# A change to a kernel

A Trainium2 kernel in Tile. Each change is traced through the code before it is run; then its result is given, and at the end why.

## The inputs

From the reference program:

~~~python
D_MODEL = 1024
BATCH = 1
SEQ = 256
DEPTH = 1
GRID_W = 64
DA_HEADS = 4
DA_HEAD_DIM = 64
DA_V_DIM = 2 * DA_HEAD_DIM
DA_WIDTH = DA_HEADS * DA_V_DIM
Q_BLOCK = 128
ROPE_THETA = 10000.0
NA_HEADS = 8
NA_HEAD_DIM = 64
NA_WIDTH = NA_HEADS * NA_HEAD_DIM
NA_KH_MAX = 8
NA_KW = 16
N_BRANCHES = 2
IN_COLS = 3 * DA_WIDTH + 3 * NA_WIDTH + N_BRANCHES * D_MODEL
IN_SPLITS = (DA_WIDTH, 2 * DA_WIDTH, 3 * DA_WIDTH,
             3 * DA_WIDTH + NA_WIDTH, 3 * DA_WIDTH + 2 * NA_WIDTH,
             3 * DA_WIDTH + 3 * NA_WIDTH)
N_EXPERTS = 32
TOP_K = 4
D_EXPERT = 1024
SWIGLU_ALPHA = 1.702
SWIGLU_LIMIT = 7.0
MOE_BLOCK = 256
LN_EPS = 1e-5
RMS_EPS = 1e-5
DEEPNORM_ALPHA = (2 * DEPTH) ** 0.25
DEEPNORM_BETA = (8 * DEPTH) ** -0.25
kernel_name = "hybrid_diffattn_natten_moe_deepnorm"
_drawn_inputs = setup_inputs
def setup_inputs(seed: int = 0) -> dict:
    key = jax.random.key(seed)
    ks = jax.random.split(key, 24)
    L = DEPTH
    f32 = jnp.float32
    def nrm(k, shape, s):
        return jax.random.normal(k, shape, f32) * s
    col_scale = jnp.concatenate([
        jnp.ones((2 * DA_WIDTH,), f32), jnp.full((DA_WIDTH,), DEEPNORM_BETA, f32),
        jnp.ones((2 * NA_WIDTH,), f32), jnp.full((NA_WIDTH,), DEEPNORM_BETA, f32),
        jnp.ones((N_BRANCHES * D_MODEL,), f32)])
    return {
        "x": nrm(ks[0], (BATCH, SEQ, D_MODEL), 1.0),
        "w_in": nrm(ks[1], (L, D_MODEL, IN_COLS), D_MODEL ** -0.5) * col_scale,
        "b_in": nrm(ks[2], (L, IN_COLS), 0.02),
        "lambda_q1": nrm(ks[3], (L, DA_HEAD_DIM), 0.1),
        "lambda_k1": nrm(ks[4], (L, DA_HEAD_DIM), 0.1),
        "lambda_q2": nrm(ks[5], (L, DA_HEAD_DIM), 0.1),
        "lambda_k2": nrm(ks[6], (L, DA_HEAD_DIM), 0.1),
        "subln_g": 1.0 + nrm(ks[7], (L, DA_V_DIM), 0.02),
        "rpb": nrm(ks[8], (L, NA_HEADS, 2 * NA_KH_MAX - 1, 2 * NA_KW - 1), 0.02),
        "w_branch_da": nrm(ks[9], (L, DA_WIDTH, D_MODEL), DA_WIDTH ** -0.5),
        "w_branch_na": nrm(ks[10], (L, NA_WIDTH, D_MODEL), NA_WIDTH ** -0.5),
        "w_out": nrm(ks[11], (L, D_MODEL, D_MODEL), D_MODEL ** -0.5) * DEEPNORM_BETA,
        "ln1_g": 1.0 + nrm(ks[12], (L, D_MODEL), 0.02),
        "ln1_b": nrm(ks[13], (L, D_MODEL), 0.02),
        "w_router": nrm(ks[14], (L, D_MODEL, N_EXPERTS), D_MODEL ** -0.5),
        "b_router": nrm(ks[15], (L, N_EXPERTS), 0.01),
        "w_mlp1": nrm(ks[16], (L, N_EXPERTS, D_MODEL, 2 * D_EXPERT), D_MODEL ** -0.5),
        "b_mlp1": nrm(ks[17], (L, N_EXPERTS, 2 * D_EXPERT), 0.02),
        "w_mlp2": nrm(ks[18], (L, N_EXPERTS, D_EXPERT, D_MODEL), D_EXPERT ** -0.5) * DEEPNORM_BETA,
        "b_mlp2": nrm(ks[19], (L, N_EXPERTS, D_MODEL), 0.02),
        "ln2_g": 1.0 + nrm(ks[20], (L, D_MODEL), 0.02),
        "ln2_b": nrm(ks[21], (L, D_MODEL), 0.02),
    }
def setup_inputs(seed=0):
    import zlib
    import numpy as np
    out = dict(_drawn_inputs(seed))
    spreads = {}
    factors = {'lambda_q1': 4.462,
     'lambda_k1': 3.372,
     'lambda_q2': 47.733,
     'subln_g': 4.156,
     'rpb': 48.772,
     'b_router': 3.014,
     'b_mlp1': 8.0,
     'b_mlp2': 6.504,
     'ln2_g': 8.718,
     'ln2_b': 8.107}
    for name, (base, spread) in spreads.items():
        noise = np.random.default_rng([zlib.crc32(name.encode()), seed]).standard_normal(out[name].shape)
        drawn = base * np.exp(spread * noise) if base else spread * noise
        out[name] = __import__('jax').numpy.asarray(drawn.astype(out[name].dtype))
    for name, factor in factors.items():
        out[name] = (out[name] * factor).astype(out[name].dtype)
    return out
~~~

## The kernel

This version passes the check below. Parts that the changes do not touch are left out, as marked.

~~~python
import math
from contextlib import ExitStack
import concourse.bass as bass
import concourse.tile as tile
from concourse import mybir
from concourse._compat import with_exitstack
from concourse.masks import make_identity
F32 = mybir.dt.float32
F32R = mybir.dt.float32r
I32 = mybir.dt.int32
AF = mybir.ActivationFunctionType
ALU = mybir.AluOpType
AX = mybir.AxisListType
T = 256
D = 1024
NE = 32
CAP = 64
RING = 11
SPL = 4
AHEAD = (4, 7)
ALPHA = 2.0 ** 0.25
LN_EPS = 1e-5
LAM_INIT = 0.8 - 0.6 * math.exp(-0.3 * 0)
LIMIT = 7.0
SIG = 1.702
NEG = -1.0e30
@with_exitstack
def block_kernel(ctx: ExitStack, tc: tile.TileContext, x, xT, w_in, cols_in, b_v, lam_v,
                 rpbx, w_da, w_na, w_out, ln1_g, ln1_b, w_router, b_router,
                 w1, b1, w2, b2, ln2_g, ln2_b, consts, out):
    nc = tc.nc
    keep = ctx.enter_context(tc.tile_pool(name="keep", bufs=1))
    ringp = ctx.enter_context(tc.tile_pool(name="ring", bufs=RING))
    splp = ctx.enter_context(tc.tile_pool(name="spl", bufs=SPL))
    big = ctx.enter_context(tc.tile_pool(name="big", bufs=1))
    pp = ctx.enter_context(tc.tile_pool(name="pp", bufs=1, space=bass.MemoryType.PSUM))
    def act(o, i, f=AF.Copy, **kw):
        return nc.scalar.activation(o, i, f, **kw)
    def tt(o, a, b, op):
        return nc.vector.tensor_tensor(out=o, in0=a, in1=b, op=op)
    def bc(src, parts=128):
        n = src.shape[-1]
        return bass.AP(tensor=src.tensor, offset=src.offset, ap=[[0, parts], [1, n]])
# ... lines 44 to 53 left out
    N1 = len(chunks)
    def m1c(e, c):
        return w1[e, c * 128:(c + 1) * 128, :].rearrange("(k p) c -> p k c", p=128), 1
    def m2c(e, c):
        return w2[e, c * 256:(c + 1) * 256, :].rearrange("(p k) c -> p k c", p=128), 2
    seq = []
    for e in range(NE + 1):
        if e < NE:
            seq += [("m1", e, c) for c in range(8)]
        if e:
            seq += [("m2", e - 1, c) for c in range(4)]
    for kind, e, c in seq:
        chunks.append((m1c if kind == "m1" else m2c)(e, c))
    NCH = len(chunks)
    ring = {}
    EXTRA = tuple(N1 + j for j in AHEAD)
    queue = [i for i in range(NCH) if i not in EXTRA]
    home = {}
    def spl_tile():
        return splp.tile([128, 2048], F32, name="ring2", tag="sp")
    def an_tile():
        return big.tile([128, 2048], F32, name="ring3", tag="an")
    def ring_tile():
        return ringp.tile([128, 2048], F32, name="ring")
    def feed(where=ring_tile, i=None, eng=nc.sync):
        if i is None:
            if not queue:
                return
            i = queue.pop(0)
        src, k = chunks[i]
        t = where()
        v = t.rearrange("p (k c) -> p k c", k=k)
        if i == 0:
            for j in range(4):
                eng.dma_start(v[:, j], src[:, j])
                load_x(j)
        elif i < 3:
            for j in range(2):
                eng.dma_start(v[:, 2 * j:2 * j + 2], src[:, 2 * j:2 * j + 2])
        else:
            eng.dma_start(v, src)
        ring[i] = t
        home[i] = where
    def refill(i):
        if i not in EXTRA:
            feed(home[i])
    parts = {}
    def split_tile():
        t = splp.tile([128, 2, 1024], F32R, name="sp", tag="sp")
        return t[:, 0], t[:, 1]
    def split(i):
        if i < N1 and (i, 0) not in parts:
            for u in range(2):
                s = ring[i][:, u * 1024:(u + 1) * 1024]
                ws = split_tile()
                act(ws[0], s)
                tt(ws[1], s, ws[0].bitcast(F32), ALU.subtract)
                k = chunks[i][1] // 2
                parts[i, u] = [w.rearrange("p (k c) -> p k c", k=k) for w in ws]
    def wsplit(i):
        k = chunks[i][1] // 2
        p = [parts.pop((i, u)) for u in range(2)]
        return [lambda r, cols=slice(None), n=n: p[r // k][n][:, r % k, cols] for n in range(2)]
    ident = keep.tile([128, 128], F32, name="ident")
    lstrict = keep.tile([128, 128], F32, name="lstrict")
    ones = keep.tile([128, 128], F32, name="ones")
    eps = keep.tile([128, 1], F32, name="eps")
    warm = keep.tile([128, 1], F32, name="warm")
    maskM = keep.tile([128, 2, NE], F32, name="maskM")
    gates = keep.tile([128, 2, NE], F32, name="gates")
    posm = keep.tile([128, 2, NE], F32, name="posm")
    most = keep.tile([1, 1], I32, name="most")
    wr = keep.tile([128, 8, NE], F32, name="wr")
    br = keep.tile([NE, 2], F32, name="br")
# ... lines 128 to 133 left out
    def preload(f, after):
        act(warm[0:1], after, f, scale=0.0, bias=eps[0:1])
    after = {}
    def at(key, f, *a):
        after.setdefault(key, []).append((f, a))
    def run_after(key):
        for f, a in after.pop(key, ()):
            f(*a)
    p1_scope = ctx.enter_context(ExitStack())
    p1 = p1_scope.enter_context(tc.tile_pool(name="p1", bufs=1))
    xTt = big.tile([128, 8, T], F32, name="xTt", tag="an")
    col = keep.tile([128, 57], F32, name="col")
    binT, gcol, g1col, b1col = col[:, 0:40], col[:, 40:41], col[:, 41:49], col[:, 49:57]
    cst = p1.tile([128, 2 * T + 64], F32, name="cst")
    cs = cst[:, 0:2 * T].rearrange("p (a t) -> p a t", a=2)
    msk = cst[:, 2 * T:]
    lamt = p1.tile([128, 4, 64], F32, name="lamt")
    def load_x(q):
        nc.sync.dma_start(xTt[:, 2 * q:2 * q + 2],
                          xT[256 * q:256 * q + 256, :].rearrange("(k p) t -> p k t", p=128))
    p = pp.tile([128, 512], F32, name="tp", bufs=1)
    for j in range(10):
        nc.tensor.matmul(p[:, 0:128], lhsT=ones, rhs=ones, start=True, stop=True)
    bv = [p1.tile([128, 1, 512], F32, name="bv", tag="nb", bufs=3) for j in range(2)]
# ... lines 158 to 166 left out
    XH = big.tile([128, 8, T], F32R, name="XH", tag="xh")
    XL = big.tile([128, 8, T], F32R, name="XL", tag="xl")
# ... lines 169 to 178 left out
    nlam = p1.tile([128, 1], F32, name="nlam")
    lt = p1.tile([128, 2, 64], F32, name="lt")
    ls = p1.tile([128, 2], F32, name="ls")
    def neg_lam():
        tt(lt[:, 0], lamt[:, 0], lamt[:, 1], ALU.mult)
        tt(lt[:, 1], lamt[:, 2], lamt[:, 3], ALU.mult)
        nc.vector.tensor_reduce(out=ls, in_=lt, axis=AX.X, op=ALU.add)
        act(ls, ls, AF.Exp)
        tt(nlam, ls[:, 1:2], ls[:, 0:1], ALU.subtract)
        nc.vector.tensor_scalar(nlam, nlam, -LAM_INIT, None, op0=ALU.add)
        nc.vector.tensor_scalar(gcol, gcol, 1.0 - LAM_INIT, None, op0=ALU.mult)
    qk_da = big.tile([128, 8, T], F32, name="qk_da", tag="qkd")
    qk_na = big.tile([128, 8, T], F32, name="qk_na", tag="qkn")
    vt = [big.tile([128, 2, 512], F32, name=f"v{j}") for j in range(2)]
    pj = {}
    def proj_t(i):
        g, s = divmod(i, 2)
        wh, wl = wsplit(i)
        if s == 0:
            pj[g] = pp.tile([128, 4, T], F32, name="pj", bufs=2)
        for k in range(4):
            kk = s * 4 + k
            for c in range(4):
                cc = slice(c * 128, (c + 1) * 128)
                for j, (a, b) in enumerate(((wh, XH), (wl, XH), (wh, XL))):
                    nc.tensor.matmul(pj[g][:, c], lhsT=a(k, cc), rhs=b[:, kk],
                                     start=(kk == 0 and j == 0 and c % 2 == 0),
                                     stop=(kk == 7 and j == 2), skip_group_check=True)
    def proj_v(i):
        g, s = divmod(i, 2)
        wh, wl = wsplit(i)
        if s == 0:
            pj[g] = pp.tile([128, 2, 512], F32, name="pj", bufs=2)
# ... lines 212 to 219 left out
    def evac_t(g, dst, f=AF.Identity):
        for c in range(4):
            act(dst[:, c], pj[g][:, c], f, bias=binT[:, 4 * g + c:4 * g + c + 1])
    def rope(dst, g):
        cb = cs[:, 0:1].to_broadcast([128, 2, T])
        for u in range(2):
            qb = p1.tile([128, 2, T], F32, name="qb", tag="pr", bufs=2)
# ... lines 227 to 229 left out
            tm = p1.tile([128, 2, T], F32, name="tm", tag="w", bufs=2)
# ... lines 231 to 236 left out
    def evac_v(g, j):
        tt(vt[j], pj[g], bv[j].to_broadcast([128, 2, 512]), ALU.add)
    SC, W, WT = {}, {}, {}
    aTsq = big.tile([128, 2, 4, T], F32, name="aTsq", tag="nh")
    aT, sq = aTsq[:, 0], aTsq[:, 1]
    PV = {}
    def da_scores(h):
        for c in range(2):
            SC[h, c] = pp.tile([128, 2, T], F32, name="sc", bufs=2)
        for q in range(2):
            for c in range(2):
                cc = slice(c * 64, (c + 1) * 64)
                nc.tensor.matmul(SC[h, c][:, q], lhsT=qk_da[cc, h, q * 128:(q + 1) * 128],
                                 rhs=qk_da[cc, 4 + h, :], start=True, stop=True)
    def da_softmax(h):
        pr = {}
        sms = {}
        for c in range(2):
            sc = SC.pop((h, c))
            sm = sms[c] = p1.tile([128, 4, 2], F32, name="sm", bufs=4)
            nc.vector.tensor_reduce(out=sm[:, 0], in_=sc, axis=AX.X, op=ALU.max)
            nc.vector.tensor_scalar(sm[:, 1], sm[:, 0], -0.125, None, op0=ALU.mult)
            pr[c] = p1.tile([128, 2, T], F32, name="pr", bufs=2)
# ... lines 260 to 263 left out
        W[h] = p1.tile([128, 2, T], F32, name="w", bufs=2)
# ... lines 265 to 269 left out
    def w_transpose(key):
        w = W.pop(key)
        tp = pp.tile([128, 2, T], F32, name="tp", bufs=1)
        for q in range(2):
            for k in range(2):
                nc.tensor.transpose(tp[:, k, q * 128:(q + 1) * 128], w[:, q, k * 128:(k + 1) * 128], ident)
        WT[key] = p1.tile([128, 2, T], F32, name="wt", bufs=2)
        act(WT[key], tp)
    def da_pv(h):
        wt = WT.pop(h)
        pv = pp.tile([128, T], F32, name="pv", bufs=1)
        for k in range(2):
            nc.tensor.matmul(pv, lhsT=vt[0][:, k, h * 128:(h + 1) * 128], rhs=wt[:, k],
                             start=(k == 0), stop=(k == 1))
        act(aT[:, h], pv)
        act(sq[:, h], aT[:, h], AF.Square)
    AA = big.tile([128, 2, 4, T], F32R, name="AA", tag="an")
    AH, AL = AA[:, 0], AA[:, 1]
    def da_norm(u):
        hh = slice(2 * u, 2 * u + 2)
        ms = pp.tile([128, 2, T], F32, name="tp", bufs=1)
        nc.tensor.matmul(ms, lhsT=ones, rhs=sq[:, hh], start=True, stop=True)
        rs = p1.tile([128, 2, T], F32, name="tm", tag="w", bufs=2)
        act(rs, ms, AF.Sqrt, scale=1.0 / 128.0, bias=eps)
        nc.vector.reciprocal(out=rs, in_=rs)
        nc.vector.scalar_tensor_tensor(out=rs, in0=aT[:, hh], scalar=gcol, in1=rs,
                                       op0=ALU.mult, op1=ALU.mult)
        act(AH[:, hh], rs)
        tt(AL[:, hh], rs, AH[:, hh].bitcast(F32), ALU.subtract)
    NB = {}
    def na_bias(h):
        NB[h] = p1.tile([128, 2, T], F32, name="nb", bufs=3)
        nc.sync.dma_start(NB[h], rpbx[h].rearrange("(q p) k -> p q k", p=128))
        v = NB[h].rearrange("p q (r c) -> p (q r) c", c=64)
        nc.gpsimd.tensor_tensor(out=v, in0=v, in1=msk[:, None, :].to_broadcast([128, 8, 64]), op=ALU.add)
    def na_scores(h):
        rr = slice((h % 2) * 64, (h % 2) * 64 + 64)
        SC["n", h] = pp.tile([128, 2, T], F32, name="sc", bufs=2)
        for q in range(2):
            nc.tensor.matmul(SC["n", h][:, q], lhsT=qk_na[rr, h // 2, q * 128:(q + 1) * 128],
                             rhs=qk_na[rr, 4 + h // 2, :], start=True, stop=True)
    def na_softmax(h):
        sc = SC.pop(("n", h))
        nb = NB.pop(h)
        s = p1.tile([128, 2, T], F32, name="pr", bufs=2)
        nc.vector.scalar_tensor_tensor(out=s, in0=sc, scalar=0.125, in1=nb, op0=ALU.mult, op1=ALU.add)
        sm = p1.tile([128, 4, 2], F32, name="sm", bufs=4)
        nc.vector.tensor_reduce(out=sm[:, 0], in_=s, axis=AX.X, op=ALU.max)
        nc.vector.tensor_scalar(sm[:, 1], sm[:, 0], -1.0, None, op0=ALU.mult)
        w = p1.tile([128, 2, T], F32, name="w", bufs=2)
# ... lines 320 to 325 left out
    NN = []
    def na_alloc():
        n = big.tile([128, 2, 4, T], F32R, name="NN", tag="nh")
        NN.extend((n[:, 0], n[:, 1]))
    def na_pv(h):
        wt = WT.pop(("n", h))
        r = (h % 2) * 64
        if h % 2 == 0:
            PV["n"] = pp.tile([128, T], F32, name="pv", bufs=1)
        pv = PV["n"]
        for k in range(2):
            nc.tensor.matmul(pv[r:r + 64], lhsT=vt[1][:, k, h * 64:(h + 1) * 64], rhs=wt[:, k],
                             start=(k == 0), stop=(k == 1), skip_group_check=True)
        if h % 2 == 1:
            act(NN[0][:, h // 2], pv)
            tt(NN[1][:, h // 2], pv, NN[0][:, h // 2].bitcast(F32), ALU.subtract)
    G = {}
    YB = {}
    MT = {}
    def gate_alloc(n):
        G[n] = big.tile([128, 8, T], F32, name="gate" + n, tag={"a": "qkd", "b": "qkn"}[n])
    def gate(n, g, half, f):
        evac_t(g, G[n][:, 4 * half:4 * half + 4], f)
    def branch(i):
# ... lines 350 to 352 left out
        y = pp.tile([128, 4, T], F32, name="pj", bufs=2)
# ... lines 354 to 361 left out
    def gate_a(half):
        y = YB[half, 0]
        for u in range(2):
            g = slice(4 * half + 2 * u, 4 * half + 2 * u + 2)
            tt(G["a"][:, g], G["a"][:, g], y[:, 2 * u:2 * u + 2], ALU.mult)
    def merge(half):
        y = YB[half, 1]
        if half == 0:
            MT["h"] = big.tile([128, 8, T], F32R, name="MH", tag="xh")
            MT["l"] = big.tile([128, 8, T], F32R, name="ML", tag="xl")
        gb = G["b"]
        for u in range(2):
            g = slice(4 * half + 2 * u, 4 * half + 2 * u + 2)
            tt(gb[:, g], gb[:, g], y[:, 2 * u:2 * u + 2], ALU.mult)
            tt(gb[:, g], gb[:, g], G["a"][:, g], ALU.add)
            act(MT["h"][:, g], gb[:, g])
            tt(MT["l"][:, g], gb[:, g], MT["h"][:, g].bitcast(F32), ALU.subtract)
    OUT = {}
    def outproj(steps):
        ws = {s: wsplit(24 + s) for s in steps}
        if 0 in steps:
            for t in range(2):
                for h in range(2):
                    nm = ("sc", "sc", "tp", "pv")[2 * t + h]
                    OUT[t, h] = pp.tile([128, 512], F32, name=nm, bufs=2 if nm == "sc" else 1)
        for t in range(2):
            tk = slice(t * 128, (t + 1) * 128)
            for h in range(2):
                hs = slice(h * 512, (h + 1) * 512)
                for s in steps:
                    wh, wl = ws[s]
                    for k in range(2):
                        kk = 2 * s + k
                        for j, (a, b) in enumerate(((MT["h"], wh), (MT["h"], wl), (MT["l"], wh))):
                            nc.tensor.matmul(OUT[t, h], lhsT=a[:, kk, tk], rhs=b(k, hs),
                                             start=(kk == 0 and j == 0), stop=(kk == 7 and j == 2),
                                             skip_group_check=True)
    late = {}
    def late_loads():
        late["x"] = big.tile([128, 2, D], F32, name="xres", tag="an")
        nc.sync.dma_start(late["x"], x.rearrange("(q p) d -> p q d", p=128))
        for nm, src in (("g", ln1_g), ("b", ln1_b)):
            late[nm] = big.tile([128, D], F32, name="ln" + nm, tag="v" + str(int(nm == "b")))
            nc.sync.dma_start(late[nm], bc(src))
    def router_loads():
        nc.sync.dma_start(wr, w_router.rearrange("(k p) e -> p k e", p=128))
        nc.sync.dma_start(br[:, 0:1], b_router.rearrange("(e o) -> e o", o=1))
    def router_fold():
        p = pp.tile([128, 512], F32, name="tp", bufs=1)
        for k in range(8):
            nc.tensor.matmul(p[:NE, 0:1], lhsT=wr[:, k], rhs=b1col[:, k:k + 1], start=(k == 0), stop=(k == 7))
        tt(br[:, 1:2], br[:, 0:1], p[:NE, 0:1], ALU.add)
        tt(wr, wr, g1col.rearrange("p (k o) -> p k o", o=1).to_broadcast([128, 8, NE]), ALU.mult)
    at(2, rope, qk_da[:, 0:4], 0)
    at(5, neg_lam)
# ... lines 417 to 448 left out
    at(23, late_loads)
    at(23, lambda: preload(AF.Sqrt, G["b"][0:1, 7, 0:1]))
    for i in range(N1):
        if i + 1 < N1:
            split(i + 1)
        if i < 20:
            (proj_v if i // 2 in (2, 5) else proj_t)(i)
        elif i < 24:
            branch(i)
        elif i < 26:
            outproj((i - 24,))
        elif i == 27:
            outproj((2, 3))
        refill(i)
        if i == N1 - 1:
            for j in range(SPL):
                feed(spl_tile)
        run_after(i)
        if i == 18:
            p1_scope.close()
            p2 = ctx.enter_context(tc.tile_pool(name="p2", bufs=1))
            extra_scope = ctx.enter_context(ExitStack())
            extra = extra_scope.enter_context(tc.tile_pool(name="extra", bufs=len(EXTRA)))
            for j in EXTRA:
                feed(lambda: extra.tile([128, 2048], F32, name="extra"), j, nc.gpsimd)
    slot = p2.tile([128, CAP], F32, name="slot")
    slotp = p2.tile([128, 1], F32, name="slotp")
    stack = p2.tile([128, NE], F32R, name="stack")
    for j in range(2):
        nc.gpsimd.iota(slotp[j * CAP:(j + 1) * CAP], pattern=[[0, 1]], base=1, channel_multiplier=1,
                       allow_small_or_imprecise_dtypes=True)
    for j in range(3):
        nc.vector.tensor_copy(stack[j * NE:(j + 1) * NE], ident[:NE, :NE])
    alid = p2.tile([128, 128], F32, name="alid")
    nc.gpsimd.iota(slot, pattern=[[1, CAP]], base=1, channel_multiplier=0,
                   allow_small_or_imprecise_dtypes=True)
    nc.gpsimd.tensor_scalar(alid, ident, ALPHA, None, op0=ALU.mult)
    order = ctx.enter_context(ExitStack())
    order.enter_context(tc.manual_schedule())
    xs1 = [big.tile([128, 2, D], F32R, name=f"x1{j}", tag=("qkd", "qkn")[j]) for j in range(2)]
    x1 = big.tile([128, 2, D], F32, name="x1", tag="nh")
    xn = late["x"]
    st = [keep.tile([128, 2, 6], F32, name="bnst", bufs=2) for t in range(2)]
    mv = [keep.tile([128, 4], F32, name="bnmv", bufs=2) for t in range(2)]
    def cut(h):
        return slice(h * 512, (h + 1) * 512)
    def residual(t, h):
        v = x1[:, t, cut(h)]
        nc.vector.scalar_tensor_tensor(out=v, in0=xn[:, t, cut(h)], scalar=ALPHA, in1=OUT[t, h],
                                       op0=ALU.mult, op1=ALU.add)
        nc.vector.bn_stats(out=st[t][:, h, :], in_=v)
    def normal(t):
        m = mv[t]
        nc.vector.bn_aggr(out=m[:, 0:2], in_=st[t])
        act(m[:, 2:3], m[:, 1:2], AF.Sqrt, bias=eps)
        nc.vector.reciprocal(out=m[:, 3:4], in_=m[:, 2:3])
        for h in range(2):
            nc.vector.tensor_scalar(xn[:, t, cut(h)], x1[:, t, cut(h)], m[:, 0:1], m[:, 3:4],
                                    op0=ALU.subtract, op1=ALU.mult)
    def affine(t, h, eng=nc.vector):
        v = x1[:, t, cut(h)]
        eng.tensor_tensor(out=v, in0=xn[:, t, cut(h)], in1=late["g"][:, cut(h)], op=ALU.mult)
        eng.tensor_tensor(out=v, in0=v, in1=late["b"][:, cut(h)], op=ALU.add)
    x1T = big.tile([128, 8, T], F32, name="x1T", tag="xh")
    lgs = {}
    def x1_high(t, h):
        act(xs1[0][:, t, cut(h)], x1[:, t, cut(h)])
    def x1_low(t, h):
        tt(xs1[1][:, t, cut(h)], x1[:, t, cut(h)], xs1[0][:, t, cut(h)].bitcast(F32), ALU.subtract)
    def turn(t):
        pt = [pp.tile([128, 4, 128], F32, name="sc", bufs=2) for u in range(2)]
        for u in range(2):
            for k in range(4):
                nc.tensor.transpose(pt[u][:, k], xn[:, t, (4 * u + k) * 128:(4 * u + k + 1) * 128], ident)
            act(x1T[:, 4 * u:4 * u + 4, t * 128:(t + 1) * 128], pt[u])
    def logits(t):
        pl = pp.tile([128, 512], F32, name="tp", bufs=1)
        for k in range(8):
            nc.tensor.matmul(pl[:NE, 0:128], lhsT=wr[:, k], rhs=x1T[:, k, t * 128:(t + 1) * 128],
                             start=(k == 0), stop=(k == 7))
        lt_ = keep.tile([NE, 128], F32, name="lgT", bufs=1)
        act(lt_, pl[:NE, 0:128], AF.Identity, bias=br[:, 1:2])
        lgs[t] = lt_
    def logits_rows(t):
        p = pp.tile([128, 512], F32, name="pv", bufs=1)
        nc.tensor.transpose(p[:, 0:NE], lgs[t], ident[:NE, :NE])
        lgs[t] = p
    def choose(t):
        pl = lgs[t][:, 0:NE]
        m8 = keep.tile([128, 8], F32, name="m8", bufs=2)
        nc.vector.max(out=m8, in_=pl)
        nm = keep.tile([128, 2], F32, name="nm", bufs=2)
        lr = keep.tile([128, NE], F32, name="lr", bufs=2)
        top = keep.tile([128, 8], F32, name="top", bufs=2)
        nc.vector.memset(top[:, 4:8], -3.0e38)
        nc.vector.tensor_copy(top[:, 0:4], m8[:, 0:4])
        nc.vector.match_replace(out=lr, in_to_replace=top, in_values=pl, imm_value=-3.4e38)
        tt(maskM[:, t], lr, pl, ALU.not_equal)
        lg = keep.tile([128, NE], F32, name="lg", bufs=2)
        nc.vector.tensor_copy(lg, pl)
        nc.vector.tensor_scalar(nm[:, 0:1], m8[:, 0:1], -1.0, None, op0=ALU.mult)
        lgs[t] = lg, nm
    PC = {}
    def count(t):
        PC[t] = pp.tile([128, 512], F32, name="sc", bufs=2)
        if t == 1:
            nc.tensor.matmul(PC[t][:, 0:NE], lhsT=ones, rhs=maskM[:, 0], start=True, stop=False)
        nc.tensor.matmul(PC[t][:, 0:NE], lhsT=lstrict, rhs=maskM[:, t], start=(t == 0), stop=True)
    def place(t):
        nc.vector.scalar_tensor_tensor(out=posm[:, t], in0=PC[t][:, 0:NE], scalar=1.0, in1=maskM[:, t],
                                       op0=ALU.add, op1=ALU.mult)
    def softmax_gates():
        for t in range(2):
            lg, nm = lgs[t]
            ex = keep.tile([128, NE], F32, name="ex", bufs=2)
            act(ex, lg, AF.Exp, bias=nm[:, 0:1])
            nc.vector.scalar_tensor_tensor(out=ex, in0=ex, scalar=1.0, in1=maskM[:, t], op0=ALU.mult,
                                           op1=ALU.mult, accum_out=nm[:, 1:2])
            nc.vector.reciprocal(out=nm[:, 1:2], in_=nm[:, 1:2])
            nc.vector.tensor_scalar(gates[:, t], ex, nm[:, 1:2], None, op0=ALU.mult)
            if t == 1:
                preload(AF.Sigmoid, ex[0:1, 0:1])
        pn = pp.tile([128, 512], F32, name="pv", bufs=1)
        for t in range(2):
            nc.tensor.matmul(pn[0:1, 0:NE], lhsT=ones[:, 0:1], rhs=maskM[:, t], start=(t == 0), stop=(t == 1))
        cmax = keep.tile([1, 1], F32, name="cmax")
        nc.vector.tensor_reduce(out=cmax, in_=pn[0:1, 0:NE], axis=AX.X, op=ALU.max)
        nc.vector.tensor_copy(most, cmax)
    P, XS, HP, HS, OP, AS, GT, GS = {}, {}, {}, {}, {}, {}, {}, {}
    def gather_alloc(g):
        P[g] = p2.tile([128, 2, 4, CAP], F32R, name="P", bufs=2)
        XS[g] = big.tile([128, 8, 4, CAP], F32, name="XS", tag=("xh", "xl")[g % 2])
    def pick(g, ts=slice(0, 2)):
        v = posm[:, ts, 4 * g:4 * g + 4].rearrange("p t (e o) -> p t e o", o=1)
        n = slot.rearrange("p (o u c) -> p o u c", o=1, u=1)
        shape = [128, v.shape[1], 4, CAP]
        return tt(P[g][:, ts], n.to_broadcast(shape), v.to_broadcast(shape), ALU.is_equal)
    def gather_mm(g, k):
        px = pp.tile([128, 4, CAP], F32, name="pv" if k % 2 else "tp", bufs=1)
        for j in range(2):
            for t in range(2):
                nc.tensor.matmul(px, lhsT=xs1[j][:, t, k * 128:(k + 1) * 128], rhs=P[g][:, t],
                                 start=(j + t == 0), stop=(j + t == 2))
        act(XS[g][:, k], px)
    rows = p2.tile([128, 512], F32R, name="rows")
    def token_rows():
        z = p2.tile([128, 2, 3, NE], F32, name="z")
        hi = z[:, :, 0].bitcast(F32R)
        nc.vector.tensor_copy(hi, gates)
        tt(z[:, :, 1], gates, z[:, :, 0], ALU.subtract)
        nc.vector.tensor_copy(z[:, :, 2], posm)
        nc.vector.memset(rows[0:64, 256:512].bitcast(F32), 0.0)
        nc.vector.memset(rows[64:96, 0:256].bitcast(F32), 0.0)
        return z
    def token_rows_turn(z):
        p = pp.tile([128, 2, 128], F32, name="pv", bufs=1)
        for t in range(2):
            nc.tensor.transpose(p[0:96, t], z[:, t].rearrange("p a e -> p (a e)"), ident)
        v = p.rearrange("p t n -> p (t n)")
        act(rows[0:64, 0:256], v[0:64])
        act(rows[64:96, 256:512], v[64:96])
    def onehot(e):
        p = pp.tile([128, 512], F32, name="pv", bufs=1)
        nc.tensor.matmul(p, lhsT=stack[0:96, e:e + 1].to_broadcast([96, 128]), rhs=rows[0:96], start=True, stop=True)
        GT[e] = p2b.tile([128, 256], F32R, name="GT", bufs=2)
        nc.vector.tensor_scalar(GT[e], p[:, 256:512], slotp[:, 0:1], None, op0=ALU.is_equal)
        GS[e] = keep.tile([128, 1], F32, name="GS", bufs=3)
        w = p2b.tile([128, 4 * CAP], F32, name="as", bufs=2)
        nc.vector.scalar_tensor_tensor(out=w, in0=GT[e].bitcast(F32), scalar=1.0, in1=p[:, 0:256], op0=ALU.mult,
                                       op1=ALU.mult, accum_out=GS[e])
    bT = []
    def bias_load():
        bT.append(big.tile([NE, 2048], F32, name="b1r", tag="xl"))
        nc.gpsimd.dma_start(bT[0], b1)
    def bias_turn():
        v = bT.pop().rearrange("e (h j p k s) -> e h s k j p", h=2, j=2, k=2, s=2)
        p = pp.tile([128, 2, 2, 2, 2, NE], F32, name="tp", bufs=1)
        for h in range(2):
            for s in range(2):
                for k in range(2):
                    for j in range(2):
                        nc.tensor.transpose(p[:, h, s, k, j], v[:, h, s, k, j], ident[:NE, :NE])
        bT.append(p2.tile([128, 2, 8, NE], F32, name="bT", bufs=1))
        act(bT[0], p.rearrange("p h s k j e -> p h (s k j) e"))
    def m1(i, e, c):
        if c == 0:
            for h in range(2):
                HP[h] = pp.tile([128, 512], F32, name="sc", bufs=2)
        for h in range(2):
            for j in range(2):
                n = h * 1024 + j * 512
                ins = nc.tensor.matmul(HP[h][j * CAP:(j + 1) * CAP], lhsT=XS[e // 4][:, c, e % 4],
                                       rhs=ring[i][:, n:n + 512], start=(c == 0), stop=(c == 7),
                                       skip_group_check=True)
        refill(i)
        if c == 7:
            HS[e] = big.tile([128, 2, 512], F32, name="hs", tag=f"v{e % 2}")
            act(HS[e][:, 0], HP[0])
            nc.vector.tensor_copy(HS[e][:, 1], HP[1])
        return ins
    def activate(e):
        AS[e] = p2b.tile([128, 4, 2, CAP], F32, name="AS", bufs=2)
        w = []
        for h in range(2):
            v = HS[e][:, h].rearrange("q (p k s) -> q s k p", k=2, s=2)
            p = pp.tile([128, 2, 2, 128], F32, name="sc", bufs=2)
            for s in range(2):
                for k in range(2):
                    nc.tensor.transpose(p[:, s, k], v[:, s, k], ident)
            gl = p2b.tile([128, 2, 4 * CAP], F32, name="gl", bufs=2)
            b = bT[0][:, h, :, e:e + 1].to_broadcast([128, 8, CAP])
# ... lines 660 to 662 left out
            s = p2b.tile([128, 4 * CAP], F32, name="as", bufs=2)
# ... lines 664 to 675 left out
    def m2(i, e, c):
        if c == 0:
            OP[e] = pp.tile([128, 512], F32, name="tp", bufs=1)
        for k in range(2):
            for j in range(2):
                n = k * 1024 + j * 512
                nc.tensor.matmul(OP[e][j * CAP:(j + 1) * CAP], lhsT=AS[e][:, c, k], rhs=ring[i][:, n:n + 512],
                                 start=(c + k == 0), stop=(c == 3 and k == 1), skip_group_check=True)
        refill(i)
        if c == 3:
            gate_o(e)
    OHL = {}
    def gate_o(e):
        oh = p2b.tile([128, 512], F32R, name="oh", bufs=1)
        ol = p2b.tile([128, 512], F32R, name="ol", bufs=1)
        act(oh, OP[e], scale=GS[e])
        nc.vector.scalar_tensor_tensor(out=ol, in0=OP[e], scalar=GS[e], in1=oh.bitcast(F32),
                                       op0=ALU.mult, op1=ALU.subtract)
        OHL[e] = oh, ol
    def combine(e):
        for w in OHL[e]:
            for t in range(2):
                for j in range(2):
                    r = slice(j * CAP, (j + 1) * CAP)
                    nc.tensor.matmul(Y[t][:, j], lhsT=GT[e][r, t * 128:(t + 1) * 128], rhs=w[r], start=False, stop=False,
                                     skip_group_check=True)
    def y_start(t, h):
        nc.tensor.matmul(Y[t][:, h], lhsT=alid, rhs=x1[:, t, cut(h)], start=True, stop=False, skip_group_check=True)
    yb = []
    def y_bias_load():
        yb.append(big.tile([64, D], F32, name="b2t", tag="v1"))
        for j in range(2):
            nc.gpsimd.dma_start(yb[0][j * NE:(j + 1) * NE], b2)
    def y_bias(h):
        bh = p2b.tile([64, 512], F32R, name="bh", tag="oh", bufs=1)
        bl = p2b.tile([64, 512], F32R, name="bl", tag="ol", bufs=1)
        act(bh, yb[0][:, cut(h)])
        tt(bl, yb[0][:, cut(h)], bh.bitcast(F32), ALU.subtract)
        for t in range(2):
            for w in bh, bl:
                nc.tensor.matmul(Y[t][:, h], lhsT=rows[0:64, t * 128:(t + 1) * 128], rhs=w, start=False, stop=False,
                                 skip_group_check=True)
    lnt = [None]
    def load_ln2():
        lnt[0] = big.tile([128, 2, D], F32, name="ln2", tag="nh")
        for j, src in enumerate((ln2_g, ln2_b)):
            nc.gpsimd.dma_start(lnt[0][0:1, j], bc(src, 1))
    def spread_ln2(j, h):
        p = pp.tile([128, 512], F32, name="pv", bufs=1)
        nc.tensor.matmul(p, lhsT=ones[0:1], rhs=lnt[0][0:1, j, cut(h)], start=True, stop=True)
        act(lnt[0][:, j, cut(h)], p)
    def row_stats(h):
        for t in range(2):
            nc.vector.bn_stats(out=st[t][:, h, :], in_=Y[t][:, h])
    for e in range(NE):
        if e:
            at(("m1", e, 2), onehot, e)
            at(("m2", e - 1, 0), activate, e)
        at(("m1", e + 2, 1) if e + 2 < NE else ("m2", e + 1, 1) if e + 1 < NE else ("m2", e, 3), combine, e)
        g = e // 4 + 1
        if g < NE // 4:
            if e % 4 == 0:
                at(("m1", e, 1), gather_alloc, g)
                at(("m1", e, 1), pick, g)
            for k in range(2):
                at(("m1", e, 5), gather_mm, g, 2 * (e % 4) + k)
    late_z = []
    def gates_late():
        preload(AF.Exp, mv[1][0:1, 2:3])
        softmax_gates()
        late_z.append(token_rows())
    at(("m1", 0, 2), gates_late)
    at(("m1", 0, 4), lambda: token_rows_turn(late_z[0]))
    at(("m1", 0, 7), onehot, 0)
    at(("m1", 0, 7), activate, 0)
    at(("m1", 0, 7), y_bias_load)
    at(("m1", 1, 4), y_bias, 0)
    at(("m1", 1, 6), y_bias, 1)
    at(("m1", NE // 2, 0), load_ln2)
    for j in range(2):
        for h in range(2):
            at(("m1", NE // 2 + 1 + j, 3 + h), spread_ln2, j, h)
    at(("m2", NE - 1, 3), row_stats, 0)
    Y = [pp.tile([128, 2, 512], F32, name="pj", bufs=2) for t in range(2)]
    residual(0, 0)
    residual(0, 1)
    normal(0)
    residual(1, 0)
    affine(0, 0)
    affine(0, 1, nc.gpsimd)
    residual(1, 1)
    bias_load()
    turn(0)
    normal(1)
    x1_high(0, 0)
    logits(0)
    y_start(0, 0)
    affine(1, 0)
    affine(1, 1, nc.gpsimd)
    turn(1)
    logits_rows(0)
    choose(0)
    x1_high(0, 1)
    y_start(0, 1)
    x1_high(1, 0)
    logits(1)
    count(0)
    feed(an_tile)
    logits_rows(1)
    x1_low(0, 0)
    gather_alloc(0)
    place(0)
    pick(0, slice(0, 1))
    bias_turn()
    choose(1)
    count(1)
    x1_low(1, 0)
    place(1)
    pick(0, slice(1, 2))
    y_start(1, 0)
    x1_high(1, 1)
    for k in range(4):
        gather_mm(0, k)
    x1_low(0, 1)
    x1_low(1, 1)
    m1(N1, *seq[0][1:])
    y_start(1, 1)
    for k in range(4, 6):
        gather_mm(0, k)
    m1(N1 + 1, *seq[1][1:])
    for k in range(6, 8):
        gather_mm(0, k)
    for j, (kind, e, c) in enumerate(seq):
        if j > 1:
            (m1 if kind == "m1" else m2)(N1 + j, e, c)
            if N1 + j == EXTRA[-1]:
                extra_scope.close()
                p2b = ctx.enter_context(tc.tile_pool(name="p2b", bufs=1))
        run_after((kind, e, c))
    order.close()
    assert not after
    def rest(e, cols):
        for j in range(2):
            pos = p2b.tile([128, 128], F32, name="rpos", tag="as", bufs=2)
            nc.gpsimd.iota(pos, pattern=[[1, 128]], base=CAP + 1 + 128 * j, channel_multiplier=0,
                           allow_small_or_imprecise_dtypes=True)
            oh = p2b.tile([128, 2, 128], F32, name="roh", tag="gl", bufs=2)
            og = p2b.tile([128, 2, 128], F32, name="rog", tag="gl", bufs=2)
            for t in range(2):
                nc.vector.tensor_scalar(oh[:, t], pos, cols[:, 0, t, 0:1], None, op0=ALU.is_equal)
                nc.vector.tensor_scalar(og[:, t], pos, cols[:, 0, t, 0:1], cols[:, 1, t, 0:1],
                                        op0=ALU.is_equal, op1=ALU.mult)
            gt = p2b.tile([128, 2, 128], F32, name="rgt", tag="GT", bufs=2)
            p = pp.tile([128, 2, 128], F32, name="pv", bufs=1)
            for t in range(2):
                nc.tensor.transpose(p[:, t], og[:, t], ident)
            act(gt, p)
            xg = big.tile([128, 8, 128], F32, name="rxg", tag="v0")
            for u in range(2):
                p = pp.tile([128, 4, 128], F32, name="sc", bufs=2)
                for k in range(4):
                    kk = 4 * u + k
                    for n in range(4):
                        v = xs1[n // 2][:, n % 2, kk * 128:(kk + 1) * 128].bitcast(F32)
                        nc.tensor.matmul(p[:, k], lhsT=v, rhs=oh[:, n % 2], start=(n == 0), stop=(n == 3))
                act(xg[:, 4 * u:4 * u + 4], p)
            aT = big.tile([128, 8, 128], F32, name="raT", tag="v1")
            def load(src, q):
                w = []
                for u in range(2):
                    w.append(ringp.tile([128, 4, 512], F32, name="rw", tag="ring"))
                    nc.sync.dma_start(w[u], src[bass.ds(e, 1), u * 512:(u + 1) * 512, q * 512:(q + 1) * 512]
                                      .rearrange("o (k p) c -> p (o k) c", p=128))
                return w
            for q in range(4):
                w = load(w1, q)
                p = pp.tile([128, 512], F32, name="tp", bufs=1)
                for k in range(8):
                    nc.tensor.matmul(p, lhsT=xg[:, k], rhs=w[k // 4][:, k % 4], start=(k == 0), stop=(k == 7))
                hb = p2b.tile([128, 256, 2], F32, name="rh", tag="oh", bufs=1)
                src = b1[bass.ds(e, 1), q * 512:(q + 1) * 512]
                nc.sync.dma_start(hb.rearrange("p a b -> p (a b)"), src.to_broadcast([128, 512]))
                tt(hb, hb, p.rearrange("p (a b) -> p a b", b=2), ALU.add)
                g = p2b.tile([128, 2, 256], F32, name="rg", tag="ol", bufs=1)
# ... lines 860 to 865 left out
                p = pp.tile([128, 2, 128], F32, name="pv", bufs=1)
# ... lines 867 to 869 left out
            for h in range(2):
                w = load(w2, h)
                p = pp.tile([128, 512], F32, name="tp", bufs=1)
                for k in range(8):
                    nc.tensor.matmul(p, lhsT=aT[:, k], rhs=w[k // 4][:, k % 4], start=(k == 0), stop=(k == 7))
                o = p2b.tile([128, 512], F32, name="ro", tag="oh", bufs=1)
# ... lines 876 to 879 left out
    with tc.If(n_most > CAP):
        cols = p2.tile([128, 2, 2, NE + 1], F32, name="rcols", tag="P", bufs=2)
        nxt = p2.tile([128, 2, 2, NE + 1], F32, name="rnext", tag="P", bufs=2)
# ... lines 883 to 891 left out
    fin = big.tile([128, 2, D], F32, name="fin", tag="qkd")
# ... lines 893 to 898 left out
    nmr = keep.tile([128, 1], F32, name="nmr")
# ... lines 900 to 947 left out
def kernel(**inputs):
# ... lines 949 to 953 left out
    for name, v in layouts(inputs).items():
        v = np.ascontiguousarray(v)
        arrays[f"in_{name}_dram"] = v
        args.append(nc.dram_tensor(f"in_{name}_dram", v.shape, mybir.dt.from_np(v.dtype),
                                   kind="ExternalInput").ap())
    o = nc.dram_tensor("out_0_dram", (T, D), F32, kind="ExternalOutput").ap()
# ... lines 960 to 964 left out
~~~

## The check

Each version is built for the chip and then run in the instruction-level simulator with its race detector on. The run must end, and the outputs must be finite and agree with the reference within bounds. A version can fail by a data race, a semaphore race, a deadlock, NaN or inf, wrong values, a read of memory that it has not written, or a refusal by the build. The simulator fills memory that was never written with NaN and refuses most reads of bytes that still belong to an earlier tile. Tile gives a tile its slot at its first write; tiles of one tag take their slots in the order in which the code first writes them, while other ready work may be reordered; a deadlock over slots is found when the kernel is built. The race detector takes semaphore waits and drains, with what follows from them, as order. Queue order serves between TensorE's matmuls and transposes, except in the row-tile case below; on another engine it does not order a compute instruction's write after an earlier compute instruction's read, whatever the distance. It also counts as data races, when nothing orders them, two engines on one PSUM bank and 32-partition quadrant, reads included; two matmuls from different row tiles of one tiling mode into one bank and quadrant; and two Pool instructions in which different Q7 cores both read or both write the same 16 partitions, the cores being counted from each operand's start partition. A wait on an engine's compute instruction covers its earlier compute instructions. Most reads of SBUF or PSUM bytes last written under another tensor's name are refused, padding included.

## Change 1, to the kernel above

~~~diff
--- before.py
+++ after.py
@@ -18,6 +18,7 @@
 RING = 11
 SPL = 4
 AHEAD = (4, 7)
+BORROW = {"xl": 3, "v": 6}
 ALPHA = 2.0 ** 0.25
 LN_EPS = 1e-5
 LAM_INIT = 0.8 - 0.6 * math.exp(-0.3 * 0)
@@ -67,12 +68,15 @@
     NCH = len(chunks)
     ring = {}
     EXTRA = tuple(N1 + j for j in AHEAD)
-    queue = [i for i in range(NCH) if i not in EXTRA]
+    ONCE = EXTRA + tuple(N1 + j for j in BORROW.values())
+    queue = [i for i in range(NCH) if i not in ONCE]
     home = {}
     def spl_tile():
         return splp.tile([128, 2048], F32, name="ring2", tag="sp")
-    def an_tile():
-        return big.tile([128, 2048], F32, name="ring3", tag="an")
+    def big_tile(tag):
+        return lambda: big.tile([128, 2048], F32, name="ring3", tag=tag)
+    def borrow(tag):
+        feed(big_tile(tag), N1 + BORROW[tag])
     def ring_tile():
         return ringp.tile([128, 2048], F32, name="ring")
     def feed(where=ring_tile, i=None, eng=nc.sync):
@@ -95,7 +99,7 @@
         ring[i] = t
         home[i] = where
     def refill(i):
-        if i not in EXTRA:
+        if i not in ONCE:
             feed(home[i])
     parts = {}
     def split_tile():
@@ -189,7 +193,8 @@
         nc.vector.tensor_scalar(gcol, gcol, 1.0 - LAM_INIT, None, op0=ALU.mult)
     qk_da = big.tile([128, 8, T], F32, name="qk_da", tag="qkd")
     qk_na = big.tile([128, 8, T], F32, name="qk_na", tag="qkn")
-    vt = [big.tile([128, 2, 512], F32, name=f"v{j}") for j in range(2)]
+    vv = big.tile([128, 2, 2, 512], F32, name="vv", tag="v")
+    vt = [vv[:, j] for j in range(2)]
     pj = {}
     def proj_t(i):
         g, s = divmod(i, 2)
@@ -400,8 +405,9 @@
     def late_loads():
         late["x"] = big.tile([128, 2, D], F32, name="xres", tag="an")
         nc.sync.dma_start(late["x"], x.rearrange("(q p) d -> p q d", p=128))
-        for nm, src in (("g", ln1_g), ("b", ln1_b)):
-            late[nm] = big.tile([128, D], F32, name="ln" + nm, tag="v" + str(int(nm == "b")))
+        gb = big.tile([128, 2, D], F32, name="lngb", tag="v")
+        for j, (nm, src) in enumerate((("g", ln1_g), ("b", ln1_b))):
+            late[nm] = gb[:, j]
             nc.sync.dma_start(late[nm], bc(src))
     def router_loads():
         nc.sync.dma_start(wr, w_router.rearrange("(k p) e -> p k e", p=128))
@@ -460,9 +466,12 @@
         elif i == 27:
             outproj((2, 3))
         refill(i)
+        if i == 23:
+            feed(big_tile("nh"))
         if i == N1 - 1:
             for j in range(SPL):
                 feed(spl_tile)
+            borrow("xl")
         run_after(i)
         if i == 18:
             p1_scope.close()
@@ -486,7 +495,7 @@
     order = ctx.enter_context(ExitStack())
     order.enter_context(tc.manual_schedule())
     xs1 = [big.tile([128, 2, D], F32R, name=f"x1{j}", tag=("qkd", "qkn")[j]) for j in range(2)]
-    x1 = big.tile([128, 2, D], F32, name="x1", tag="nh")
+    x1 = xs1[1].bitcast(F32)
     xn = late["x"]
     st = [keep.tile([128, 2, 6], F32, name="bnst", bufs=2) for t in range(2)]
     mv = [keep.tile([128, 4], F32, name="bnmv", bufs=2) for t in range(2)]
@@ -618,18 +627,21 @@
                                        op1=ALU.mult, accum_out=GS[e])
     bT = []
     def bias_load():
-        bT.append(big.tile([NE, 2048], F32, name="b1r", tag="xl"))
-        nc.gpsimd.dma_start(bT[0], b1)
+        bT.append(p2.tile([128, 512], F32, name="b1r", tag="P", bufs=2))
+        nc.gpsimd.dma_start(bT[0], b1.rearrange("e (q n) -> (e q) n", q=4))
     def bias_turn():
-        v = bT.pop().rearrange("e (h j p k s) -> e h s k j p", h=2, j=2, k=2, s=2)
-        p = pp.tile([128, 2, 2, 2, 2, NE], F32, name="tp", bufs=1)
+        v = bT.pop().rearrange("r (p k s) -> r s k p", k=2, s=2)
+        p = pp.tile([128, 2, 2, NE, 2, 2], F32, name="tp", bufs=1)
+        for s in range(2):
+            for k in range(2):
+                nc.tensor.transpose(p[:, s, k].rearrange("p e h j -> p (e h j)"), v[:, s, k], ident)
+        bT.append(p2.tile([128, 2, 4, 2, NE], F32, name="bT", bufs=1))
+        v = p.rearrange("p s k e h j -> p (s k) e h j")
         for h in range(2):
-            for s in range(2):
-                for k in range(2):
-                    for j in range(2):
-                        nc.tensor.transpose(p[:, h, s, k, j], v[:, h, s, k, j], ident[:NE, :NE])
-        bT.append(p2.tile([128, 2, 8, NE], F32, name="bT", bufs=1))
-        act(bT[0], p.rearrange("p h s k j e -> p h (s k j) e"))
+            for j in range(2):
+                act(bT[0][:, h, :, j], v[:, :, :, h, j])
+        bT[0] = bT[0].rearrange("p h a j e -> p h (a j) e")
+    hs = []
     def m1(i, e, c):
         if c == 0:
             for h in range(2):
@@ -642,7 +654,9 @@
                                        skip_group_check=True)
         refill(i)
         if c == 7:
-            HS[e] = big.tile([128, 2, 512], F32, name="hs", tag=f"v{e % 2}")
+            if not hs:
+                hs.append(big.tile([128, 2, 2, 512], F32, name="hs", tag="v"))
+            HS[e] = hs[0][:, e % 2]
             act(HS[e][:, 0], HP[0])
             nc.vector.tensor_copy(HS[e][:, 1], HP[1])
         return ins
@@ -703,21 +717,22 @@
         nc.tensor.matmul(Y[t][:, h], lhsT=alid, rhs=x1[:, t, cut(h)], start=True, stop=False, skip_group_check=True)
     yb = []
     def y_bias_load():
-        yb.append(big.tile([64, D], F32, name="b2t", tag="v1"))
-        for j in range(2):
-            nc.gpsimd.dma_start(yb[0][j * NE:(j + 1) * NE], b2)
+        for h in range(2):
+            yb.append(p2b.tile([64, 512], F32, name="b2t", tag="gl", bufs=2))
+            for j in range(2):
+                nc.gpsimd.dma_start(yb[h][j * NE:(j + 1) * NE], b2[:, cut(h)])
     def y_bias(h):
         bh = p2b.tile([64, 512], F32R, name="bh", tag="oh", bufs=1)
         bl = p2b.tile([64, 512], F32R, name="bl", tag="ol", bufs=1)
-        act(bh, yb[0][:, cut(h)])
-        tt(bl, yb[0][:, cut(h)], bh.bitcast(F32), ALU.subtract)
+        act(bh, yb[h])
+        tt(bl, yb[h], bh.bitcast(F32), ALU.subtract)
         for t in range(2):
             for w in bh, bl:
                 nc.tensor.matmul(Y[t][:, h], lhsT=rows[0:64, t * 128:(t + 1) * 128], rhs=w, start=False, stop=False,
                                  skip_group_check=True)
     lnt = [None]
     def load_ln2():
-        lnt[0] = big.tile([128, 2, D], F32, name="ln2", tag="nh")
+        lnt[0] = big.tile([128, 2, D], F32, name="ln2", tag="qkn")
         for j, src in enumerate((ln2_g, ln2_b)):
             nc.gpsimd.dma_start(lnt[0][0:1, j], bc(src, 1))
     def spread_ln2(j, h):
@@ -735,8 +750,8 @@
         g = e // 4 + 1
         if g < NE // 4:
             if e % 4 == 0:
-                at(("m1", e, 1), gather_alloc, g)
-                at(("m1", e, 1), pick, g)
+                at(("m1", e, 4), gather_alloc, g)
+                at(("m1", e, 4), pick, g)
             for k in range(2):
                 at(("m1", e, 5), gather_mm, g, 2 * (e % 4) + k)
     late_z = []
@@ -747,16 +762,17 @@
     at(("m1", 0, 2), gates_late)
     at(("m1", 0, 4), lambda: token_rows_turn(late_z[0]))
     at(("m1", 0, 7), onehot, 0)
-    at(("m1", 0, 7), activate, 0)
-    at(("m1", 0, 7), y_bias_load)
-    at(("m1", 1, 4), y_bias, 0)
-    at(("m1", 1, 6), y_bias, 1)
-    at(("m1", NE // 2, 0), load_ln2)
+    at(("m1", 1, 0), activate, 0)
+    at(("m1", 8, 3), y_bias_load)
+    at(("m1", 8, 4), y_bias, 0)
+    at(("m1", 8, 6), y_bias, 1)
+    at(("m1", NE - 4, 7), load_ln2)
     for j in range(2):
         for h in range(2):
-            at(("m1", NE // 2 + 1 + j, 3 + h), spread_ln2, j, h)
+            at(("m1", NE - 3 + j, 3 + h), spread_ln2, j, h)
     at(("m2", NE - 1, 3), row_stats, 0)
     Y = [pp.tile([128, 2, 512], F32, name="pj", bufs=2) for t in range(2)]
+    bias_load()
     residual(0, 0)
     residual(0, 1)
     normal(0)
@@ -764,7 +780,6 @@
     affine(0, 0)
     affine(0, 1, nc.gpsimd)
     residual(1, 1)
-    bias_load()
     turn(0)
     normal(1)
     x1_high(0, 0)
@@ -780,26 +795,27 @@
     x1_high(1, 0)
     logits(1)
     count(0)
-    feed(an_tile)
+    feed(big_tile("an"))
+    borrow("v")
     logits_rows(1)
     x1_low(0, 0)
+    bias_turn()
+    choose(1)
+    y_start(1, 0)
     gather_alloc(0)
     place(0)
     pick(0, slice(0, 1))
-    bias_turn()
-    choose(1)
     count(1)
+    x1_high(1, 1)
     x1_low(1, 0)
     place(1)
     pick(0, slice(1, 2))
-    y_start(1, 0)
-    x1_high(1, 1)
+    y_start(1, 1)
     for k in range(4):
         gather_mm(0, k)
     x1_low(0, 1)
     x1_low(1, 1)
     m1(N1, *seq[0][1:])
-    y_start(1, 1)
     for k in range(4, 6):
         gather_mm(0, k)
     m1(N1 + 1, *seq[1][1:])
@@ -830,7 +846,8 @@
             for t in range(2):
                 nc.tensor.transpose(p[:, t], og[:, t], ident)
             act(gt, p)
-            xg = big.tile([128, 8, 128], F32, name="rxg", tag="v0")
+            xga = big.tile([128, 2, 8, 128], F32, name="rxg", tag="v")
+            xg = xga[:, 0]
             for u in range(2):
                 p = pp.tile([128, 4, 128], F32, name="sc", bufs=2)
                 for k in range(4):
@@ -839,7 +856,7 @@
                         v = xs1[n // 2][:, n % 2, kk * 128:(kk + 1) * 128].bitcast(F32)
                         nc.tensor.matmul(p[:, k], lhsT=v, rhs=oh[:, n % 2], start=(n == 0), stop=(n == 3))
                 act(xg[:, 4 * u:4 * u + 4], p)
-            aT = big.tile([128, 8, 128], F32, name="raT", tag="v1")
+            aT = xga[:, 1]
             def load(src, q):
                 w = []
                 for u in range(2):
~~~

### Trace

**Step 1. Hunks, in order.**
- Constants and feed: `BORROW` adds chunks N1+3 (tag "xl") and N1+6 (tag "v"). `ONCE` leaves these and EXTRA out of `queue` and `refill`.
- `vv`, `lngb`, `hs` and `rxg` become single 8 KiB tiles of tag "v", replacing "v0" and "v1".
- Feeds: `big_tile("nh")` after i == 23, `borrow("xl")` after i == 27, `borrow("v")` after `count(0)`.
- `x1` becomes `xs1[1].bitcast(F32)`, tag "qkn".
- `b1r` moves to p2 tag "P" as [128,512]; `bias_turn` is rewritten.
- `HS[e]` becomes a half of the one `hs` tile.
- `b2t` becomes two [64,512] tiles of p2b tag "gl". `y_bias` indexes them.
- `ln2` moves from tag "nh" to "qkn", loaded at ("m1", 28, 7).
- Callbacks: pick at c 4; `activate, 0` from ("m1",0,7) to ("m1",1,0); y_bias at expert 8; spread_ln2 at experts 29 and 30.
- The prologue is reordered. `rest` takes xg and aT from one tile.

**Step 2. Ring accounting.** N1 is 28, since outproj uses chunks 24 to 27. Is every chunk fed before use? Chunks 31 and 34 are borrowed, 32 and 35 come from EXTRA. The queue runs 0..30, 33, 36, 37 and on. With 11 initial tiles (the initial feed is left out) and 24 refills, the feed at i == 23 lands on chunk 39, used at seq[11]. Nothing is missing at its read.

**Step 3. Tag "xl".** First writes run XL, ML, borrowed ring3, XS[1]. ML is last read by `outproj((2, 3))`, before `borrow("xl")`. Chunk 31 is read at m1(0,3), and XS[1] is first written by `gather_mm` at ("m1",0,5). The order suits.

**Step 4. Tag "v".** lngb is last read by affine(1,1), before `borrow("v")`. Chunk 34 is read at m1(0,6), and `hs` is first written at m1(0,7). That closes.

**Step 5. x1 over xs1[1].** Can `x1_low` destroy x1 before another reader? In code order, y_start(0,0) and x1_high(0,0) precede x1_low(0,0). y_start(1,0) and x1_high(1,0) precede x1_low(1,0). y_start(0,1), y_start(1,1), x1_high(0,1) and x1_high(1,1) all precede the last two. Input and output are the same elements in place. gather_mm k 0..3 reads columns below 512, already low. No fault here.

**Step 6. Prologue queues.** PE: bias_turn, y_start(1,0), count(1), y_start(1,1), gather. VectorE: x1_low(0,0), choose(1), place(0), pick, x1_low(1,0), place(1). count(1) needs choose(1), which needs only logits_rows(1), so there is no cycle.

**Step 7. bias_turn.** Row r is e·4 + h·2 + j, and the columns are (p k s). Each transpose takes [128,128] at stride 4 and writes 128 contiguous floats. The tile p holds 2·2·128 = 512 floats, one bank. Four copies give bT as h, (s k), j, e; merging a and j restores the old (s k j) order. b1r and P[0] fill the two "P" slots; P[1], at ("m1",0,4), comes after bias_turn's read. Values and slots agree.

**Step 8. b2t in "gl".** activate(7) runs at ("m2",6,0), before expert 8, and activate(8) at ("m2",7,0), after y_bias(1). combine(6) at ("m1",8,1) frees oh and ol before y_bias(0) at c 4. The printed lines leave the slots free (part of activate is left out).

**Step 9. activate(0) at ("m1",1,0).** Are PSUM slots free? seq begins m1(0,0..7), then m1(1,0..7), then m2(0,0..3). The loop calls m1 first and `run_after((kind, e, c))` next. At c == 0, m1 runs:
`for h in range(2): HP[h] = pp.tile([128, 512], F32, name="sc", bufs=2)`
Its matmuls then write both tiles, so after m1(1,0) both "sc" slots belong to expert 1. They are released after `act(HS[e][:, 0], HP[0])` and `tensor_copy(HS[e][:, 1], HP[1])`, which exist only at c == 7.

activate(0) then asks for `p = pp.tile([128, 2, 2, 128], F32, name="sc", bufs=2)` and writes it by `nc.tensor.transpose`. Is there a third bank? sc takes 2, tp 1, pv 1 and pj two tiles of two banks, which is 8 in all; the Trainium skill gives 8 banks per partition. None is spare.

Could m1(1,1..7) overtake the transposes? This section is inside `tc.manual_schedule()`, so the written order stands, and all are TensorE instructions. The transposes come before m1(1,1). They wait for a bank that only m1(1,7) and its evacuation can free, and m1(1,7) stands behind them: a cycle.

The old key ("m1",0,7) ran after expert 0's evacuation and before expert 1's first matmul, so both slots could free. The other activations, at ("m2", e-1, 0), also lie between a c == 7 and the next c == 0. Only the moved call breaks this.

**Step 10. ln2 in "qkn".** Who reads xs1[1] after ("m1",28,7)? The last gather_mm is at ("m1",27,5). However, `rest`, traced later in `tc.If(n_most > CAP)`, still reads `xs1[n // 2][:, n % 2, ...]`, and n = 2, 3 selects xs1[1]. Thus ln2's first write, the gpsimd DMA, waits for a release that depends on matmuls behind it in code. `spread_ln2` reads `ln2`, and `rest`'s matmuls into `Y` come behind it on TensorE. This is a second slot cycle. Previously "nh" held x1, which the printed part of rest does not read; rest is partly left out, but these lines are printed.

**Step 11. Remaining places.** rxg in tag "v" follows hs, whose last use is activate(31), before rest. `fin` in "qkd" follows rest. XS[2] at ("m1",4,5) comes after XS[0]'s last read at m1(3,7). These suit.

**Step 12. Weighing.** Two circular slot waits stand, both independent of data and timing. The one met first is activate(0) wanting an "sc" bank while expert 1's HP holds both; ln2 over the still-read xs1[1] comes later. Both would surface while the kernel is built, before any value is computed. The forecast is a deadlock.

Verdict before the run: it deadlocks (chance of passing: 3 in 100).

### Result

The version deadlocked.

~~~text
DeadlockException: Deadlock detected!
Tile sc_2405 (needed by I-2406, InstMatmult from kernel.py::671) is waiting for a slot of tag 'sc' (without tag= or offset=, a tile's tag is its name) of pool 'pp' (bufs=2); all of that tag's slots are held by sc_2396, sc_2397.
Tile ring_2435 (needed by I-2436, InstDMACopy from kernel.py::98) is waiting for a slot of tag 'ring' (without tag= or offset=, a tile's tag is its name) of pool 'ring' (bufs=11); all of that tag's slots are held by ring_1862, ring_1930, ring_1984, ring_2016, ring_2024, ring_2074, ring_2278, ring_2296, ring_2314, ring_2360, ring_2402.
If the tiles on a line above must be live at the same time, raise bufs= for their tag or give some of them another tag.
  line 977, in kernel: with tile.TileContext(nc) as tc:
~~~

## Trying a fix

Step 9 found this: sc_2405 is the bank of `activate(0)`'s transpose I-2406; sc_2396 and sc_2397 are expert 1's `HP`. The old key restores the order. ring_2435 is a stalled refill. Step 10's `ln2` cycle is mended too: "xh" is free after m1(27,7).

~~~diff
--- before.py
+++ after.py
@@ -733,5 +733,5 @@
     lnt = [None]
     def load_ln2():
-        lnt[0] = big.tile([128, 2, D], F32, name="ln2", tag="qkn")
+        lnt[0] = big.tile([128, 2, D], F32, name="ln2", tag="xh")
         for j, src in enumerate((ln2_g, ln2_b)):
             nc.gpsimd.dma_start(lnt[0][0:1, j], bc(src, 1))
@@ -763,5 +763,5 @@
     at(("m1", 0, 4), lambda: token_rows_turn(late_z[0]))
     at(("m1", 0, 7), onehot, 0)
-    at(("m1", 1, 0), activate, 0)
+    at(("m1", 0, 7), activate, 0)
     at(("m1", 8, 3), y_bias_load)
     at(("m1", 8, 4), y_bias, 0)
~~~

After m1(0,7) both "sc" banks await only expert 0's evacuation, and `p2b` is already open. `XS[6]` leaves "xh" at m1(27,7), while `XS[7]` lives in "xl", so `ln2` at ("m1", 28, 7) waits only for earlier reads; both tiles are 8 KiB. The remaining risk is a left-out line that uses "xh", or a build objection to `x1` written as F32 in an F32R tile. Chance of passing: 83 in 100.

The patched version was refused by the build.

~~~text
DOES NOT COMPILE: [INTERNAL_ERROR] [NCC_INLA001] Unhandled exception with message: === BIR verification failed ===
Reason: Instruction output is consumed by FP32r matmult I-2249 but is not rounded to FP32r
Instruction: I-2111
Opcode: TensorScalarPtr
Instruction Source: (TensorScalarPtr: I-2111)Source Kernel "kernel:"File "kernel.py",line 506
Output index: 0
Argument AP:
Access Pattern: [[2048,128],[1,512]]
Offset: 0
Memory Location: {x11_2100}@SB<0,177696>(128x8192)#Internal DebugInfo: <x11_2100||[128, 2, 1024]>
[cut]
~~~

### A second try, on top of the first

The first try's deadlock message is gone; a refusal it hid now shows. The Tile build passes, then the compiler rejects I-2111, the `scalar_tensor_tensor` of `residual(0, 0)` at line 506. Its output is 512 columns of x11_2100, the tile `xs1[1]`, written as F32 because the change set `x1 = xs1[1].bitcast(F32)`. I-2249 reads that tile as FP32r; the only printed FP32r reader of `xs1[1]` is `gather_mm`. `x1_low` rounds the bytes in between, yet the earlier F32 writer is refused. Rounding `x1` would lose its low part, and a separate `x1` would need 8 KiB, at the cost of a borrowed chunk. The repair reads the low half as F32, with `P` bitcast likewise; `rest` already reads `xs1` so.

~~~diff
--- before.py
+++ after.py
@@ -597,5 +597,8 @@
         for j in range(2):
             for t in range(2):
-                nc.tensor.matmul(px, lhsT=xs1[j][:, t, k * 128:(k + 1) * 128], rhs=P[g][:, t],
+                a, b = xs1[j][:, t, k * 128:(k + 1) * 128], P[g][:, t]
+                if j:
+                    a, b = a.bitcast(F32), b.bitcast(F32)
+                nc.tensor.matmul(px, lhsT=a, rhs=b,
                                  start=(j + t == 0), stop=(j + t == 2))
         act(XS[g][:, k], px)
~~~

No printed FP32r matmul then reads `xs1[1]`, so F32 writes through `x1` are allowed. Values stay: F32 products of the low half with a one-hot `P`. One PSUM group then mixes F32R and F32 matmuls, as `Y` already does with `y_start` and `combine`. Slots and order are unchanged. The remaining risks are a second build objection and a race that the simulator has not yet had a chance to show. Chance of passing: 82 in 100.

The patched version passed the check.

The run confirms both patches together, in the simulator and not on a chip. It does not show whether the "xh" hunk was needed, since no run left it out with the old key back. The patch cures both faults: the old key returns, and no printed FP32r matmul reads `xs1[1]`. It gives up FP32r in the low half of `gather_mm`. "at the cost of a borrowed chunk" is too narrow: "nh" would cost the ring tile fed at i == 23.

## Why change 1 failed

The deadlock rests on a rule of the build: under `tc.manual_schedule()`, with `bufs=2`, an instruction that needs a third tile of a tag cannot stand ahead, on its own engine, of instructions that must run before one of the two is freed. The old key protected it, since expert 0's evacuation was already written and expert 1's first matmul was not.

The second fault rests on a rule that the compiler's refusal states for this writer: an output such as this `scalar_tensor_tensor`'s, consumed by an FP32r matmul, must be rounded to FP32r. The refused writer is the residual's, although `x1_low` overwrites those elements with rounded values before the gather, so a later rounding in the same tile did not satisfy the check. Before the change `x1` was a tile of its own in "nh", read only by instructions that take F32.

On a chip. The build stops while the instructions are being ordered, so no program exists and nothing reaches a chip.

The trace in hindsight. Step 9 decided the first run; its bank count, 2 + 1 + 1 + 4 = 8, holds. The trace did not name the ring wait.

Step 5 asked only whether `x1_low` destroys `x1` before a reader. Its order holds, but "No fault here" is refuted: the F32 writes through the bitcast are refused for an FP32r reader of the same tile. Step 12 therefore missed a fault that stood behind the deadlock.

Step 10's cycle, `ln2` in "qkn" against the reads of `xs1[1]` in `rest`, was never run alone: the first message lists no such tile, and the first patch had moved `ln2` before the next run. The patched version keeps `ln2` in "xh" and keeps `x1` in the bytes of `xs1[1]`.

Step 2's 11 initial feeds and part of step 8 rested on left-out lines.

To carry over. When a callback that allocates tiles is moved within a manually scheduled sequence, list which tiles of its tag are still held at the new point. If they fill the tag's slots, check that the instructions that free the slots it needs are not written behind the callback. When two tiles are merged by a bitcast, check the order of the accesses and also the dtype of each writer against each matmul that reads the tile.
